# Weight low parts moved from GpSimd to the Vector engine, and the feed-forward product rounding moved to the Scalar engine

A Trainium2 kernel in raw Bass, reviewed for correctness before it was run.

## The reference

~~~python
import math
import jax, jax.numpy as jnp
from jax import lax
import numpy as np
D_MODEL = 1024
BATCH = 1
SEQ = 512
DEPTH = 2
CHUNK = 64
HEAD_DIM = 64
N_HEADS = (D_MODEL // 2) // HEAD_DIM
N_KV_HEADS = N_HEADS // 4
Q_PER_KV = N_HEADS // N_KV_HEADS
ATTN_WIDTH = N_HEADS * HEAD_DIM
KV_WIDTH = N_KV_HEADS * HEAD_DIM
WINDOW = 128
WINDOW_CHUNKS = WINDOW // CHUNK
POOL_WINDOWS = (2, 4, 8, 16)
POOL_GROUPS = len(POOL_WINDOWS)
POOL_WIDTH = D_MODEL // 2
POOL_GROUP_DIM = POOL_WIDTH // POOL_GROUPS
D_FF = ((8 * D_MODEL // 3 + 255) // 256) * 256
IN_WIDTH = ATTN_WIDTH + 2 * KV_WIDTH + POOL_WIDTH + 2 * D_MODEL
ROPE_THETA = 10000.0
EPS = 1e-6
N_ADA = 9
kernel_name = "hybrid_swa_sink_pool_macaron_adaln"
def _rmsnorm(x, g):
    xf = x.astype(jnp.float32)
    y = xf * lax.rsqrt(jnp.mean(xf * xf, axis=-1, keepdims=True) + EPS)
    return (y * g.astype(jnp.float32)).astype(x.dtype)
def _modulate(xn, shift, scale):
    return xn * (1 + scale[:, None, :]) + shift[:, None, :]
def _swiglu(u, w_up, w_down):
    a, b = jnp.split(u @ w_up, 2, axis=-1)
    return (jax.nn.silu(a) * b) @ w_down
def _rope_tables(positions, dtype):
    inv_freq = ROPE_THETA ** (-jnp.arange(0, HEAD_DIM, 2, dtype=jnp.float32) / HEAD_DIM)
    ang = positions.astype(jnp.float32)[..., None] * inv_freq
    return (jnp.cos(ang)[:, :, None, :].astype(dtype),
            jnp.sin(ang)[:, :, None, :].astype(dtype))
def _rope(x, cos, sin):
    half = HEAD_DIM // 2
    x1, x2 = x[..., :half], x[..., half:]
    return jnp.concatenate([x1 * cos - x2 * sin, x2 * cos + x1 * sin], axis=-1)
def _window_attention(q, k, v, sinks):
    B, S = q.shape[0], q.shape[1]
    n_chunks = S // CHUNK
    qc = q.reshape(B, n_chunks, CHUNK, N_KV_HEADS, Q_PER_KV, HEAD_DIM)
    def band(t):
        tc = t.reshape(B, n_chunks, CHUNK, N_KV_HEADS, HEAD_DIM)
        pad = jnp.zeros((B, WINDOW_CHUNKS - 1, CHUNK, N_KV_HEADS, HEAD_DIM), t.dtype)
        tp = jnp.concatenate([pad, tc], axis=1)
        return jnp.concatenate([tp[:, j:j + n_chunks] for j in range(WINDOW_CHUNKS)], axis=2)
    kb, vb = band(k), band(v)
    s = jnp.einsum("bcqhgd,bckhd->bhgcqk", qc, kb).astype(jnp.float32) * (HEAD_DIM ** -0.5)
    key_chunk = jnp.arange(n_chunks)[:, None] + (jnp.arange(WINDOW) // CHUNK)[None, :] - (WINDOW_CHUNKS - 1)
    valid = (key_chunk >= 0)[None, None, None, :, None, :]
    s = jnp.where(valid, s, -jnp.inf)
    sink = sinks.astype(jnp.float32).reshape(1, N_KV_HEADS, Q_PER_KV, 1, 1, 1)
    m = jnp.maximum(jnp.max(s, axis=-1, keepdims=True), sink)
    e = jnp.exp(s - m)
    probs = e / (jnp.sum(e, axis=-1, keepdims=True) + jnp.exp(sink - m))
    o = jnp.einsum("bhgcqk,bckhd->bcqhgd", probs.astype(v.dtype), vb)
    return o.reshape(B, S, ATTN_WIDTH)
def _multiscale_pool(p, w_group, scale):
    B, S = p.shape[0], p.shape[1]
    pf = p.astype(jnp.float32).reshape(B, S, POOL_GROUPS, POOL_GROUP_DIM)
    csum = jnp.cumsum(pf, axis=1)
    pos = jnp.arange(S)
    means = []
    for gi, w in enumerate(POOL_WINDOWS):
        cg = csum[:, :, gi]
        lagged = jnp.pad(cg, ((0, 0), (w, 0), (0, 0)))[:, :S]
        count = jnp.minimum(pos + 1, w).astype(jnp.float32)
        means.append((cg - lagged) / count[None, :, None])
    mixed = (jnp.stack(means, axis=2) - pf).astype(p.dtype)
    y = jnp.einsum("bsgi,gio->bsgo", mixed, w_group).reshape(B, S, POOL_WIDTH)
    return y * scale
def _token_mixing(u, w_in, q_norm_g, k_norm_g, sinks, w_pool_grp, pool_scale,
                  w_attn_o, w_pool_o, w_out, cos, sin):
    B, S = u.shape[0], u.shape[1]
    z = u @ w_in
    i1 = ATTN_WIDTH
    i2 = i1 + KV_WIDTH
    i3 = i2 + KV_WIDTH
    i4 = i3 + POOL_WIDTH
    i5 = i4 + D_MODEL
    q, k, v, p, g_a, g_p = jnp.split(z, [i1, i2, i3, i4, i5], axis=-1)
    q = _rope(_rmsnorm(q.reshape(B, S, N_HEADS, HEAD_DIM), q_norm_g), cos, sin)
    k = _rope(_rmsnorm(k.reshape(B, S, N_KV_HEADS, HEAD_DIM), k_norm_g), cos, sin)
    v = v.reshape(B, S, N_KV_HEADS, HEAD_DIM)
    y_attn = _window_attention(q, k, v, sinks) @ w_attn_o
    y_pool = _multiscale_pool(p, w_pool_grp, pool_scale) @ w_pool_o
    merged = jax.nn.sigmoid(g_a) * y_attn + jax.nn.sigmoid(g_p) * y_pool
    return merged @ w_out
def setup_inputs(seed: int = 0) -> dict:
    key = jax.random.key(seed)
    ks = jax.random.split(key, 20)
    f32 = jnp.float32
    def nrm(k, shape, scale):
        return jax.random.normal(k, shape, f32) * scale
    x = nrm(ks[0], (BATCH, SEQ, D_MODEL), 1.0)
    c = nrm(ks[1], (BATCH, D_MODEL), 1.0)
    start = jax.random.randint(ks[2], (BATCH, 1), 0, 64, dtype=jnp.int32) * CHUNK
    positions = start + jnp.arange(SEQ, dtype=jnp.int32)[None, :]
    return {
        "x": x,
        "c": c,
        "positions": positions,
        "w_ada": nrm(ks[3], (DEPTH, D_MODEL, N_ADA * D_MODEL), 0.5 * D_MODEL ** -0.5),
        "b_ada": nrm(ks[4], (DEPTH, N_ADA * D_MODEL), 0.02),
        "norm_g": 1.0 + nrm(ks[5], (DEPTH, 3, D_MODEL), 0.05),
        "w_ff1_up": nrm(ks[6], (DEPTH, D_MODEL, 2 * D_FF), D_MODEL ** -0.5),
        "w_ff1_down": nrm(ks[7], (DEPTH, D_FF, D_MODEL), D_FF ** -0.5),
        "w_in": nrm(ks[8], (DEPTH, D_MODEL, IN_WIDTH), D_MODEL ** -0.5),
        "q_norm_g": 1.0 + nrm(ks[9], (DEPTH, HEAD_DIM), 0.05),
        "k_norm_g": 1.0 + nrm(ks[10], (DEPTH, HEAD_DIM), 0.05),
        "sinks": nrm(ks[11], (DEPTH, N_HEADS), 0.5),
        "w_pool_grp": nrm(ks[12], (DEPTH, POOL_GROUPS, POOL_GROUP_DIM, POOL_GROUP_DIM), POOL_GROUP_DIM ** -0.5),
        "pool_scale": 1.0 + nrm(ks[13], (DEPTH, POOL_WIDTH), 0.1),
        "w_attn_o": nrm(ks[14], (DEPTH, ATTN_WIDTH, D_MODEL), ATTN_WIDTH ** -0.5),
        "w_pool_o": nrm(ks[15], (DEPTH, POOL_WIDTH, D_MODEL), POOL_WIDTH ** -0.5),
        "w_out": nrm(ks[16], (DEPTH, D_MODEL, D_MODEL), D_MODEL ** -0.5),
        "w_ff2_up": nrm(ks[17], (DEPTH, D_MODEL, 2 * D_FF), D_MODEL ** -0.5),
        "w_ff2_down": nrm(ks[18], (DEPTH, D_FF, D_MODEL), D_FF ** -0.5),
    }
def reference(x, c, positions, w_ada, b_ada, norm_g, w_ff1_up, w_ff1_down, w_in,
              q_norm_g, k_norm_g, sinks, w_pool_grp, pool_scale, w_attn_o, w_pool_o,
              w_out, w_ff2_up, w_ff2_down):
    B = x.shape[0]
    cos, sin = _rope_tables(positions, x.dtype)
    c_act = jax.nn.silu(c)
    for l in range(DEPTH):
        ada = (c_act @ w_ada[l] + b_ada[l]).reshape(B, N_ADA, D_MODEL)
        u = _modulate(_rmsnorm(x, norm_g[l, 0]), ada[:, 0], ada[:, 1])
        x = x + 0.5 * ada[:, 2][:, None, :] * _swiglu(u, w_ff1_up[l], w_ff1_down[l])
        u = _modulate(_rmsnorm(x, norm_g[l, 1]), ada[:, 3], ada[:, 4])
        mix = _token_mixing(u, w_in[l], q_norm_g[l], k_norm_g[l], sinks[l], w_pool_grp[l],
                            pool_scale[l], w_attn_o[l], w_pool_o[l], w_out[l], cos, sin)
        x = x + ada[:, 5][:, None, :] * mix
        u = _modulate(_rmsnorm(x, norm_g[l, 2]), ada[:, 6], ada[:, 7])
        x = x + 0.5 * ada[:, 8][:, None, :] * _swiglu(u, w_ff2_up[l], w_ff2_down[l])
    return x
_drawn_inputs = setup_inputs
def setup_inputs(seed=0):
    import zlib
    import numpy as np
    out = dict(_drawn_inputs(seed))
    spreads = {}
    factors = {'norm_g': 2.914, 'q_norm_g': 8.0, 'k_norm_g': 8.0, 'sinks': 8.0}
    for name, (base, spread) in spreads.items():
        noise = np.random.default_rng([zlib.crc32(name.encode()), seed]).standard_normal(out[name].shape)
        drawn = base * np.exp(spread * noise) if base else spread * noise
        out[name] = __import__('jax').numpy.asarray(drawn.astype(out[name].dtype))
    for name, factor in factors.items():
        out[name] = (out[name] * factor).astype(out[name].dtype)
    return out
~~~

## The kernel before

This version passed the check below.

Parts that the change does not touch are left out, as marked.

~~~python
from contextlib import ExitStack
import numpy as np
import concourse.bass as bass
from concourse import mybir
F32 = mybir.dt.float32
F32R = mybir.dt.float32r
I32 = mybir.dt.int32
ALU = mybir.AluOpType
ACT = mybir.ActivationFunctionType
AX_X = mybir.AxisListType.X
P = 128
D = 1024
S = 512
DEPTH = 2
CHUNK = 64
N_CHUNKS = S // CHUNK
HEAD = 64
N_HEADS = 8
N_KV = 2
QPK = N_HEADS // N_KV
POOL_WINDOWS = (2, 4, 8, 16)
PAD = max(POOL_WINDOWS)
D_FF = 2816
N_ADA = 9
EPS = 1e-6
ROPE_THETA = 10000.0
KT = D // P
JT = S // P
HALF_FT = D_FF // P // 2
ATTN_W = N_HEADS * HEAD
KV_W = N_KV * HEAD
POOL_W = D // 2
Q_OFF, K_OFF = 0, ATTN_W
P_OFF = ATTN_W + 2 * KV_W
GA_OFF = P_OFF + POOL_W
STAGE_SLOTS, BANKS = 3, 5
STAGE_W = HALF_FT * 2 * P
HI_W = HALF_FT * P
AHEAD = 3
FF_TILES = 2 * HALF_FT + KT
FF_LOADS = FF_TILES // 2
T_K, T_V, T_P = 4, 5, 6
T_GA = T_P + len(POOL_WINDOWS)
T_GP = T_GA + KT
T_Y = T_GP + KT
T_OUT = T_Y + 2 * KT
MIX_TILES = T_OUT + KT
MIX_LOADS = ([(t, 2) for t in range(0, T_GA, 2)]
# ... lines 49 to 51 left out
TILES = 4 * FF_TILES + MIX_TILES
LOADS = 4 * FF_LOADS + len(MIX_LOADS)
assert FF_TILES % BANKS == 0 and MIX_TILES % BANKS == 0
assert FF_LOADS % STAGE_SLOTS == 0 and len(MIX_LOADS) % STAGE_SLOTS == 0
LOADED = 64
V_ORDER = (2, 3, 4, 5, 6, 7, 8, 0, 1)
C_ADA, C_NORM, C_POOL, C_QG, C_KG = 0, N_ADA * KT, N_ADA * KT + 3 * KT, N_ADA * KT + 3 * KT + 4, N_ADA * KT + 3 * KT + 5
C_C = C_KG + 1
N_ROWS = C_C + KT
ADA_W = 512
FF_ADA = 3 * KT
MIX_ADA = 3 * 2 * KT
ADA_PIECES = 4 * FF_ADA + MIX_ADA
FF_GROUPS, MIX_GROUPS = 3, 6
ADA_GROUPS = 4 * FF_GROUPS + MIX_GROUPS
FF_STEPS = list(range(FF_ADA))
MIX_STEPS = ([0, 0, 1, 1, 2, 2, 3, 4] + [6, 6] + list(range(7, 13)) + list(range(14, 22))
             + [23, 23, 24, 24, 25, 25, 26, 26] + list(range(29, 37)) + [39, 40, 41, 42, 42, 43, 43, 44])
MIX_SUMS = {5: 0, 22: 2, 28: 3, 38: 4, 46: 5}
MIX_SUM_MIDDLE = {14: 1}
NEWTON = 12
VEC_STEPS = 2 + 3 * 3
FH = S // 2
HX = KT + 1
U_STEPS = 2 * KT
FIRST = AHEAD
OUT_BANKS = 4
QK = (T_K, 0, 1, 2, 3)
ATT0 = T_P + 6
SOFT = 6 * N_CHUNKS
def soft_a(a):
    return 6 * a + 3
K_ID, K_SWAP, K_HEADS, K_FREQ, K_SIGN, K_CNT = 0, P, 2 * P, 2 * P + 2, 2 * P + 3, 2 * P + 4
K_W = K_CNT + len(POOL_WINDOWS) * PAD
# ... lines 86 to 88 left out
ROUND = 12582912.0
SIN_MAX = 3.1415925
# ... lines 91 to 102 left out
def trunk(nc, x, c, positions, w_ada, b_ada, norm_g, w_ff1_up, w_ff1_down, w_in, q_norm_g, k_norm_g,
          sinks, w_pool_grp, pool_scale, w_attn_o, w_pool_o, w_out, w_ff2_up, w_ff2_down, consts, out):
    ctx = ExitStack()
    with ctx:
# ... lines 107 to 133 left out
        LO = HALF_FT - KT
# ... lines 135 to 198 left out
        bank = [ctx.enter_context(nc.psum_tensor(f"bank{i}", [P, S], F32)) for i in range(BANKS)]
        ps5, ps6, ps7 = [ctx.enter_context(nc.psum_tensor(f"ps{i}", [P, S], F32)) for i in (5, 6, 7)]
        def sem(name):
            return ctx.enter_context(nc.semaphore(name))
# ... lines 203 to 265 left out
        stored = sem("stored")
        def tiles_before(l, i, half=0):
            return l * TILES + (0, 2 * FF_TILES, 2 * FF_TILES + MIX_TILES)[i] + half * FF_TILES
        def loads_before(l, i, half=0):
# ... lines 270 to 273 left out
        def adds_before(l, i, half=0):
            return (KT - 2) + l * 5 * (KT - 2) + (0, 2, 3)[i] * (KT - 2) + half * (KT - 2)
        def products_before(l, i, half):
            return l * 4 * HALF_FT + (0, 0, 2)[i] * HALF_FT + half * HALF_FT
        def pieces_before(l, i, half=0):
# ... lines 279 to 283 left out
        CALLS = 9
# ... lines 285 to 288 left out
        DONE = BANKS + 1
        def ff_load_of(n):
            return n // 2, n % 2
        MIX_LOAD_OF = {t + j: (i, j) for i, (t, k) in enumerate(MIX_LOADS) for j in range(k)}
        def depth(kind, n):
            if kind == "ff":
                return KT if n < 2 * HALF_FT or n >= FF_TILES else HALF_FT
            return QPK if T_Y <= n < T_OUT else KT
        def slot_of(kind, n):
            if kind == "ff" or n >= MIX_TILES:
                if kind == "mix":
# ... lines 300 to 305 left out
            return i % STAGE_SLOTS, i // STAGE_SLOTS + 1, j
        def stage_tile(t, kind, n):
            s, _, j = slot_of(kind, n)
            k = depth(kind, n)
            return t[s][:, 0:k * 2 * P].rearrange("p (k c) -> p k c", c=2 * P)[:, :, j * P:(j + 1) * P]
        def hi_tile(n, k):
            return w_hi[n % BANKS][:, 0:k * P].rearrange("p (k c) -> p k c", c=P)
        N_CONSTS = 16 * 10
        N_LATE = 16 * (2 * DEPTH + 1)
        block = ctx.enter_context(nc.Block())
        @block.sync
        def _(sp):
            def ff_half(l, i, half, up, down):
# ... lines 319 to 321 left out
                for n in range(FF_LOADS):
                    s = n % STAGE_SLOTS
                    dst = stage[s][:, :].rearrange("p (k c) -> p k c", c=2 * P)
                    sp.wait_ge(tile_done, tiles_before(l, i, half) + 2 * n - 5 + DONE)
                    if n < HALF_FT:
                        for j in range(2):
# ... lines 328 to 337 left out
                assert sent == FF_ADA
            def ada_piece(l, i, half, a):
                g, k = divmod(a, KT)
                src = w_ada.rearrange("l (k p) n -> l k p n", p=P)
# ... lines 342 to 362 left out
                else:
                    next_layer(bass.ds(half * 3 * ADA_W, ADA_W))
            def mix(l):
                in_v = w_in.rearrange("l (k p) n -> l p k n", p=P)
                ao_v = w_attn_o.rearrange("l (g t p) n -> l g p t n", g=N_KV, p=HEAD)
# ... lines 368 to 370 left out
                for n, (t, k) in enumerate(MIX_LOADS):
# ... lines 372 to 375 left out
                    else:
                        last = sum(MIX_LOADS[n - STAGE_SLOTS]) - 1
                    sp.wait_ge(tile_done, tiles_before(l, 1) + last + DONE)
                    if t < T_K:
                        for j in range(2):
# ... lines 381 to 419 left out
            for s in range(2):
                sp.wait_ge(tile_done, DEPTH * TILES + 2 * s - 5 + DONE)
                sp.dma_start(stage[s][:, 0:KT * 2 * P].rearrange("p (k c) -> p k c", c=2 * P),
                             w_out.rearrange("l (k p) n -> l p k n", p=P)[0, :, :, 0:2 * P]).then_inc(loaded[s], LOADED)
            for t in range(2 * JT):
# ... lines 425 to 432 left out
        def _(pool):
            def low_part(kind, base, n):
                pool.wait_ge(hi_ready, base + n + 1)
                t = stage_tile(stage, kind, n)
                nc.gpsimd.tensor_tensor(stage_tile(w_lo, kind, n), t, hi_tile(n, depth(kind, n)),
                                        ALU.subtract).then_inc(lo_ready, 1)
            def window_sums(l, g):
                pool.wait_ge(mix_read, l * 26 + T_P + g + 1)
                if g:
                    pool.wait_ge(pool_mixed, (l * 4 + g) * 3)
                src = pool_in[g % 2]
                for i in range(g + 1):
                    step = 1 << i
                    done = l * 10 + g * (g + 1) // 2 + i
                    if i:
                        pool.wait_ge(pool_step, done)
                    nc.gpsimd.tensor_tensor(pool_s[i % 2][:, PAD:], src[:, PAD:], src[:, PAD - step:PAD + S - step],
                                            ALU.add).then_inc(pool_step, 1)
                    src = pool_s[i % 2]
            def u_low(l, i):
                for q in range(U_STEPS):
                    h, k = divmod(q, KT)
                    pool.wait_ge(u_hi_ready, (l * 3 + i) * U_STEPS + q + 1)
                    nc.gpsimd.tensor_tensor(u_lo[:, k, h * FH:(h + 1) * FH], u_f[:, q % 4, :],
                                            u_hi[:, k, h * FH:(h + 1) * FH], ALU.subtract).then_inc(u_lo_ready, 1)
            nc.gpsimd.memset(ones[:, :], 1.0).then_inc(pads_zeroed, 1)
            for n in range(1, AHEAD):
                low_part("ff", 0, n)
            with pool.Fori(0, DEPTH) as l:
                u_low(l, 0)
                with pool.Fori(0, 2) as half:
                    for n in range(FF_TILES):
                        low_part("ff", tiles_before(l, 0, half), n + AHEAD)
                u_low(l, 1)
                for n in range(MIX_TILES):
                    low_part("mix", tiles_before(l, 1), n + AHEAD)
                    if n == 1:
                        for t in (*pool_in, *pool_s):
                            nc.gpsimd.memset(t[:, 0:PAD], 0.0).then_inc(pads_zeroed, 1)
                        pool.wait_ge(pads_zeroed, l * 4 + 5)
                    if T_P - 1 <= n < T_P + 3:
                        window_sums(l, n - T_P + 1)
                u_low(l, 2)
                with pool.Fori(0, 2) as half:
                    for n in range(FF_TILES):
                        low_part("ff", tiles_before(l, 2, half), n + AHEAD)
        @block.scalar
        def _(act):
            def round_weights(kind, tiles, loads, n):
                s, count, _ = slot_of(kind, n)
                act.wait_ge(loaded[s], LOADED * (loads + count))
                act.wait_ge(tile_done, tiles + n - BANKS + DONE)
                nc.scalar.activation(hi_tile(n, depth(kind, n)), stage_tile(stage, kind, n), ACT.Copy
                                     ).then_inc(hi_ready, 1)
            def square(x_count, m, adds):
                parts = [(m, slice(0, S))] if m < KT - 1 else [(m, slice(0, FH)), (m + 1, slice(FH, S))]
                for step, frames in parts:
                    act.wait_ge(x_updated, x_count + step + 1)
                    if 1 < m == step:
                        act.wait_ge(squares_added, adds + m - 1)
                    nc.scalar.activation((squares if m else sq_sum)[:, frames], x_t[:, m, frames], ACT.Square
                                         ).then_inc(squared, 1)
            def round_u(l, i):
                for q in range(U_STEPS):
                    h, k = divmod(q, KT)
                    act.wait_ge(u_f_ready, (l * 3 + i) * U_STEPS + q + 1)
                    nc.scalar.activation(u_hi[:, k, h * FH:(h + 1) * FH], u_f[:, q % 4, :], ACT.Copy
                                         ).then_inc(u_hi_ready, 1)
            def ff_half(l, i, half):
                tiles, loads = tiles_before(l, i, half), loads_before(l, i, half)
                for n in range(FF_TILES):
                    round_weights("ff", tiles, loads, n + AHEAD)
                    if n < 2 * HALF_FT and n % 2 == 0:
                        j = n // 2
                        act.wait_ge(tile_done, tiles + n + DONE)
                        if j >= 2:
                            act.wait_ge(product_ready, products_before(l, i, half) + j - 1)
                        nc.scalar.activation(silu[:, j % 2, :], bank[n % BANKS][:, :], ACT.Silu
                                             ).then_inc(silu_ready, 1)
                    if n >= 2 * HALF_FT:
                        square(x_before(l, i, half), n - 2 * HALF_FT, adds_before(l, i, half))
            def attend(l, a):
                if 1 <= a <= N_CHUNKS:
                    act.wait_ge(probs_turned, l * N_CHUNKS + a)
                    nc.scalar.activation(probs_t[:, :], ps6[:, :], ACT.Copy).then_inc(probs_kept, 1)
                if a < N_CHUNKS:
                    keys = slice(0, CHUNK) if a == 0 else slice(0, 2 * CHUNK)
                    act.wait_ge(soft_step, l * SOFT + soft_a(a))
                    for b in range(4):
                        nc.scalar.activation(probs[a % 2][:, b, keys], ps5[:, b * P:(b + 1) * P][:, keys], ACT.Exp,
                                             scale=HEAD ** -0.5, bias=neg_max[:, a % 2, b:b + 1],
                                             accum_out=e_sum[:, a % 2, b:b + 1]).then_inc(exp_ready, 1)
                    nc.scalar.activation(e_sink[:, a % 2, :], sink_d[:, a % 2, :], ACT.Exp).then_inc(exp_ready, 1)
            def mix(l):
                tiles, loads = tiles_before(l, 1), loads_before(l, 1)
                for n in range(MIX_TILES):
                    if not T_P <= n < T_Y:
                        round_weights("mix", tiles, loads, n + AHEAD)
                    if n == T_P:
                        for h in range(2):
                            act.wait_ge(v_turned, l * 2 + h + 1)
                            nc.scalar.activation(v_win[:, 4 * h:4 * h + 4, :].rearrange("p c d -> p (c d)"),
                                                 (ps6, ps7)[h][:, :], ACT.Copy).then_inc(v_kept, 1)
                    if n < 5:
                        act.wait_ge(mix_read, l * 26 + n + 1)
# ... lines 538 to 540 left out
                    if T_GA <= n < T_Y:
                        g = n - T_GA
                        act.wait_ge(tile_done, tiles + n + DONE)
                        dst = gate_a[:, g, :] if g < KT else gate_p[g - KT][:, :]
                        if 3 <= g < KT:
# ... lines 546 to 550 left out
                    if T_P <= n < T_Y:
                        round_weights("mix", tiles, loads, n + AHEAD)
                    if n >= T_OUT:
                        square(x_before(l, 1), n - T_OUT, adds_before(l, 1))
# ... lines 555 to 582 left out
            nc.scalar.activation(cos_t[:, :], angle[:, :], ACT.Sin, scale=0.5).then_inc(act_step, 1)
            for n in range(AHEAD):
                s, count, _ = slot_of("ff", n)
                act.wait_ge(loaded[s], LOADED * count)
                nc.scalar.activation(hi_tile(n, KT), stage_tile(stage, "ff", n), ACT.Copy).then_inc(hi_ready, 1)
            with act.Fori(0, DEPTH) as l:
                round_u(l, 0)
                with act.Fori(0, 2) as half:
                    ff_half(l, 0, half)
                round_u(l, 1)
                mix(l)
                round_u(l, 2)
                with act.Fori(0, 2) as half:
                    ff_half(l, 2, half)
            for t in range(1, 2 * JT, 2):
                h, j = divmod(t, JT)
                act.wait_ge(turned, KT + t + 1)
                nc.scalar.activation(out_rows[:, j, h * D // 2:(h + 1) * D // 2], bank[t % OUT_BANKS][:, :], ACT.Copy
                                     ).then_inc(turned_kept_act, 1)
        @block.vector
        def _(dve):
            def rsqrt_step(count, src, columns, over, step):
                v, y, t = nw_v[:, columns], nw_y[:, columns], nw_t[:, columns]
                if step:
                    dve.wait_ge(newton, count + step)
                if step == 0:
                    ins = nc.vector.tensor_scalar(v, src, 1.0 / over, EPS, ALU.mult, ALU.add)
                elif step == 1:
                    ins = nc.vector.tensor_scalar(y.bitcast(I32), v.bitcast(I32), 1, None, ALU.logical_shift_right)
                elif step == 2:
                    ins = nc.vector.tensor_scalar(y.bitcast(I32), y.bitcast(I32), -1.0, float(0x5F3759DF),
                                                  ALU.mult, ALU.add)
                elif step % 3 == 0:
                    ins = nc.vector.tensor_tensor(t, y, y, ALU.mult)
                elif step % 3 == 1:
                    ins = nc.vector.scalar_tensor_tensor(t, t, -0.5, v, ALU.mult, ALU.mult)
                else:
                    ins = nc.vector.scalar_tensor_tensor(y, t, 1.5, y, ALU.add, ALU.mult)
                ins.then_inc(newton, 1)
            def vectors(l, i):
                count = l * VEC_STEPS + 2 + i * 3
                first = (3 * i - 2) % N_ADA * KT
                dve.wait_ge(ada_added, groups_before(l, i) + 1)
                both = shift_b[:, i, :, :].rearrange("p v k -> p (v k)")
                dve.wait_ge(vec_step, count)
                nc.vector.tensor_tensor(both, ada_sum[:, first:first + 2 * KT], lay[:, C_ADA + first:C_ADA + first + 2 * KT],
                                        ALU.add).then_inc(vec_step, 1)
                dve.wait_ge(vec_step, count + 1)
                nc.vector.scalar_tensor_tensor(scale[:, i, :], shift_b[:, i, 1, :], 1.0,
                                               lay[:, C_NORM + i * KT:C_NORM + (i + 1) * KT], ALU.add, ALU.mult
                                               ).then_inc(vec_step, 1)
                nc.vector.memset(ada_sum[:, first - KT:first + 2 * KT], 0.0).then_inc(vec_step, 1)
            def make_gate(l, i, half):
                at = 3 * i * KT
                count = 10 * l + (0, 4, 6)[i] + 2 * half
                dve.wait_ge(ada_added, groups_before(l, i) + 3)
                nc.vector.tensor_tensor(gate_v[:, :], ada_sum[:, at:at + KT], lay[:, C_ADA + at:C_ADA + at + KT], ALU.add
                                        ).then_inc(gate_step, 1)
                dve.wait_ge(gate_step, count + 1)
                nc.vector.tensor_scalar(gate[:, i, :], gate_v[:, :], 0.5, None, ALU.mult).then_inc(gate_step, 1)
                dve.wait_ge(gate_step, count + 2)
# ... lines 644 to 650 left out
            def normalise(l, i):
                base = (l * 3 + i) * U_STEPS
                def divide(q):
                    h, k = divmod(q, KT)
                    if k == 0:
                        dve.wait_ge(rstd_spread, (l * 3 + i) * 2 + h + 1)
                    if q >= 4:
                        dve.wait_ge(u_f_ready, base + q - 3)
                    frames = slice(h * FH, (h + 1) * FH)
                    nc.vector.tensor_tensor(xn[:, q % 4, :], x_t[:, k, frames], (ps6, ps7)[h][:, frames], ALU.mult
                                            ).then_inc(xn_ready, 1)
                def full(q):
                    h, k = divmod(q, KT)
                    dve.wait_ge(xn_ready, base + q + 1)
                    if q >= 4:
                        dve.wait_ge(u_lo_ready, base + q - 3)
                    nc.vector.tensor_scalar(u_f[:, q % 4, :], xn[:, q % 4, :], scale[:, i, k:k + 1],
                                            shift_b[:, i, 0, k:k + 1], ALU.mult, ALU.add).then_inc(u_f_ready, 1)
# ... lines 669 to 680 left out
                full(U_STEPS - 1)
            def update_x(l, i, half, m, n, tiles):
                x_count, adds = x_before(l, i, half), adds_before(l, i, half)
                def update(product, frames):
                    nc.vector.scalar_tensor_tensor(x_t[:, m, frames], product[:, frames], gate[:, i, m:m + 1],
                                                   x_t[:, m, frames], ALU.mult, ALU.add).then_inc(x_updated, 1)
                if m < KT - 1:
                    dve.wait_ge(tile_done, tiles + n + DONE)
                    update(bank[n % BANKS], slice(0, S))
                    if m >= 2:
# ... lines 691 to 695 left out
                stats(first_call(l, i, half), sums_before(l, i, half) + 1, 0)
                dve.wait_ge(tile_done, tiles + n + DONE)
                update(bank[n % BANKS], slice(FH, S))
            def add_squares(x_count, m, adds):
# ... lines 700 to 702 left out
                nc.vector.tensor_tensor(sq_sum[:, :], sq_sum[:, :], squares[:, :], ALU.add).then_inc(squares_added, 1)
            def ada_piece(l, i, half, a):
                count, k = pieces_before(l, i, half), a % KT
                dve.wait_ge(ada_in[a % 2], 16 * (l * (ADA_PIECES // 2) + (0, FF_ADA, FF_ADA + MIX_ADA // 2)[i]
                                                 + half * (FF_ADA // 2) + a // 2 + 1))
                c_k = c_act[:, k:k + 1]
                if k == 0:
                    dve.wait_ge(ada_reduced, groups_before(l, i, half) + a // KT + 1)
                    nc.vector.tensor_scalar(ada_acc[:, :], ada_stage[a % 2][:, :], c_k, None, ALU.mult
                                            ).then_inc(ada_used, 1)
                else:
                    dve.wait_ge(ada_used, count + a + 2)
                    nc.vector.scalar_tensor_tensor(ada_acc[:, :], ada_stage[a % 2][:, :], c_k, ada_acc[:, :],
                                                   ALU.mult, ALU.add).then_inc(ada_used, 1)
            def ada_group(l, i, half, g):
                count = groups_before(l, i, half) + g
                dve.wait_ge(ada_reduced, count + 2)
                s = ada_sum[:, bass.ds(3 * i * KT + 4 * g + half * 12, 4)]
                nc.vector.tensor_tensor(s, s, ps7[:, 0:4], ALU.add).then_inc(ada_added, 1)
            def ff_half(l, i, half):
                tiles = tiles_before(l, i, half)
                count = products_before(l, i, half)
                for n in range(FF_TILES):
                    if n < 2 * HALF_FT and n % 2 == 1:
                        j = n // 2
                        dve.wait_ge(silu_ready, count + j + 1)
                        dve.wait_ge(tile_done, tiles + n + DONE)
                        if j:
                            dve.wait_ge(h_lo_ready, count + j)
                        nc.vector.tensor_tensor(prod[:, j % 2, :], silu[:, j % 2, :], bank[n % BANKS][:, :], ALU.mult
                                                ).then_inc(product_ready, 1)
                        dve.wait_ge(product_ready, count + j + 1)
                        nc.vector.tensor_copy(h_hi[:, j, :], prod[:, j % 2, :]).then_inc(h_hi_ready, 1)
                        dve.wait_ge(h_hi_ready, count + j + 1)
                        nc.vector.tensor_tensor(h_lo[:, j, :], prod[:, j % 2, :], h_hi[:, j, :], ALU.subtract
                                                ).then_inc(h_lo_ready, 1)
                    if n >= 2 * HALF_FT:
                        update_x(l, i, half, n - 2 * HALF_FT, n, tiles)
                    if n and n % 8 == 0 and n // 8 <= FF_GROUPS:
                        ada_group(l, i, half, n // 8 - 1)
                    if n == 18:
                        make_gate(l, i, half)
                    if n < FF_ADA:
                        ada_piece(l, i, half, n)
            def read_tile(tiles, n, dst):
                dve.wait_ge(tile_done, tiles + n + DONE)
                nc.vector.tensor_copy(dst, bank[n % BANKS][:, :]).then_inc(mix_read, 1)
            def widen_rstd(l, i):
                if i:
                    dve.wait_ge(qk_spread, l * 5 + i)
                nc.vector.tensor_copy(rstd_b[:, :].rearrange("p (j c) -> p j c", c=HEAD),
                                      nw_y[:, 8 * QK[i]:8 * QK[i] + 8].unsqueeze(2).to_broadcast([P, 8, HEAD])
                                      ).then_inc(rstd_copied, 1)
            def norm_qk(l, i):
                dve.wait_ge(qk_spread, l * 5 + i + 1)
                g = C_KG if QK[i] == T_K else C_QG
                raw = qk_raw[:, QK[i], :]
                nc.vector.scalar_tensor_tensor(raw, ps6[:, :], lay[:, g:g + 1], raw, ALU.mult, ALU.mult
                                               ).then_inc(qk_normed, 1)
            def rope(l, i):
                count = l * 15 + 3 * i
                if i:
                    dve.wait_ge(rope_step, count)
                dve.wait_ge(qk_swapped, l * 5 + i + 1)
# ... lines 767 to 779 left out
            def pool_mix(l, g):
# ... lines 781 to 784 left out
                nc.vector.scalar_tensor_tensor(own[:, 2 * PAD:], s[:, 2 * PAD:], 1.0 / POOL_WINDOWS[g],
                                               own[:, 2 * PAD:], ALU.mult, ALU.subtract).then_inc(pool_mixed, 1)
                dve.wait_ge(pool_mixed, count + 2)
                nc.vector.tensor_tensor(own[:, PAD:2 * PAD], edge[:, :], own[:, PAD:2 * PAD], ALU.subtract
                                        ).then_inc(pool_mixed, 1)
            def pool_out(l, g):
# ... lines 791 to 794 left out
                dve.wait_ge(pool_y_step, count + 1)
                nc.vector.tensor_copy(h_hi[:, 4 + g, :], pool_y[:, :]).then_inc(pool_y_step, 1)
                dve.wait_ge(pool_y_step, count + 2)
                nc.vector.tensor_tensor(h_lo[:, LO + 4 + g, :], pool_y[:, :], h_hi[:, 4 + g, :], ALU.subtract
                                        ).then_inc(pool_y_step, 1)
            def attend(l, a):
# ... lines 801 to 813 left out
                if a >= 2:
# ... lines 815 to 817 left out
                    for g in range(N_KV):
                        r = slice(g * HEAD, (g + 1) * HEAD)
                        o = ps7[r, g * 256:(g + 1) * 256].rearrange("p (t q) -> p t q", q=CHUNK)
                        dst = h_hi[r, 0:QPK, ch * CHUNK:(ch + 1) * CHUNK]
                        nc.vector.tensor_copy(dst, o).then_inc(attn_step, 1)
                        dve.wait_ge(attn_step, count + 2 * g + 1)
                        nc.vector.tensor_tensor(h_lo[r, LO:LO + QPK, ch * CHUNK:(ch + 1) * CHUNK], o, dst, ALU.subtract
                                                ).then_inc(attn_step, 1)
                if a < N_CHUNKS:
# ... lines 827 to 834 left out
                    nc.vector.tensor_tensor(p, p, inv_den[:, :].unsqueeze(2).to_broadcast([P, 4, w]), ALU.mult
                                            ).then_inc(soft_step, 1)
            def merged(l, n, tiles):
                m, which = divmod(n - T_Y, 2)
                count = (l * KT + m) * 4
                dve.wait_ge(tile_done, tiles + n + DONE)
                if which == 0:
                    if m == 0:
                        dve.wait_ge(gate_read, (l + 1) * 2 * KT)
                    else:
                        dve.wait_ge(merge_step, count)
                    nc.vector.scalar_tensor_tensor(merge[:, 0, :], gate_a[:, m, :], 1.0, bank[n % BANKS][:, :],
                                                   ALU.add, ALU.mult).then_inc(mix_read, 1)
                    return
                nc.vector.scalar_tensor_tensor(merge[:, 1, :], gate_p[m][:, :], 1.0, bank[n % BANKS][:, :],
                                               ALU.add, ALU.mult).then_inc(mix_read, 1)
                dve.wait_ge(mix_read, l * 26 + 10 + (n - T_Y) + 1)
                nc.vector.tensor_tensor(merge[:, 0, :], merge[:, 0, :], merge[:, 1, :], ALU.add).then_inc(merge_step, 2)
                dve.wait_ge(merge_step, count + 2)
                nc.vector.tensor_copy(u_hi[:, m, :], merge[:, 0, :]).then_inc(merge_step, 1)
                dve.wait_ge(merge_step, count + 3)
                nc.vector.tensor_tensor(u_lo[:, m, :], merge[:, 0, :], u_hi[:, m, :], ALU.subtract
                                        ).then_inc(merge_step, 1)
            def mix(l):
                tiles = tiles_before(l, 1)
                for n in range(MIX_TILES):
                    if T_P + 2 <= n <= T_P + 5:
                        pool_mix(l, n - T_P - 2)
                    if T_P + 1 <= n <= T_P + 4:
                        rope(l, n - T_P - 1)
                        norm_qk(l, n - T_P)
                        if n - T_P + 1 < 5:
                            widen_rstd(l, n - T_P + 1)
                    if n in MIX_SUM_MIDDLE:
                        ada_group(l, 1, 0, MIX_SUM_MIDDLE[n])
                    if n == 0:
                        nc.vector.memset(k_rot[HEAD:, 0, :], 0.0)
                        nc.vector.memset(k_rot[0:HEAD, 1, :], 0.0)
                    if n == T_Y:
                        make_gate(l, 1, 0)
                    if n < 5:
                        read_tile(tiles, n, qk_raw[:, n, :])
                    if n == T_V:
                        read_tile(tiles, n, v_t[:, :])
                        ada_group(l, 1, 0, MIX_SUMS[n])
                        dve.wait_ge(qk_summed, (l + 1) * 5)
                        for step in range(NEWTON):
                            rsqrt_step(newton_before(CALLS * l + 5), ps5[:, 0:40], slice(0, 40), HEAD, step)
                        dve.wait_ge(newton, newton_before(CALLS * l + 6))
                        widen_rstd(l, 0)
                    if T_P <= n < T_P + 4:
                        if n == T_P:
                            dve.wait_ge(pads_zeroed, l * 4 + 5)
                        if n >= T_P + 2:
                            dve.wait_ge(pool_grouped, l * 4 + n - T_P - 1)
                        read_tile(tiles, n, pool_in[n % 2][:, PAD:])
                    if n == T_P:
                        norm_qk(l, 0)
# ... lines 893 to 911 left out
            def angles():
# ... lines 913 to 920 left out
                dve.wait_ge(setup_step, DEPTH + 3)
                nc.vector.tensor_scalar(turns[:, :], turns[:, :], ROUND, None, ALU.subtract).then_inc(setup_step, 1)
                for i, part in enumerate((TWO_PI_1, TWO_PI_2, TWO_PI_3)):
                    dve.wait_ge(setup_step, DEPTH + 4 + i)
# ... lines 925 to 965 left out
            nc.vector.tensor_scalar(cos_t[:, :], cos_t[:, :], -2.0, 1.0, ALU.mult, ALU.add).then_inc(setup_step, 1)
            dve.wait_ge(hi_ready, 1)
            nc.vector.tensor_tensor(stage_tile(w_lo, "ff", 0), stage_tile(stage, "ff", 0), hi_tile(0, KT), ALU.subtract
                                    ).then_inc(lo_ready, 1)
            dve.wait_ge(first_reduced, 1)
            nc.vector.tensor_copy(ada_sum[:, (N_ADA - 2) * KT:], ps7[:, 0:2 * KT]).then_inc(ada_added, 1)
# ... lines 972 to 991 left out
        def _(pe):
            mm = nc.tensor.matmul
            def tile(kind, base, n, rhs_hi, rhs_lo, before=None, middle=None):
                k_n = depth(kind, n)
                hi, lo = hi_tile(n, k_n), stage_tile(w_lo, kind, n)
                pe.wait_ge(hi_ready, base + n + 1)
                pe.wait_ge(lo_ready, base + n + 1)
                for k in range(k_n):
                    if before:
# ... lines 1001 to 1007 left out
            def u_parts():
                return lambda k: u_hi[:, k, :], lambda k: u_lo[:, k, :]
            def last_tile(kind, base, n, rhs_hi, rhs_lo, stats_of):
                k_n = depth(kind, n)
                hi, lo = hi_tile(n, k_n), stage_tile(w_lo, kind, n)
                pe.wait_ge(hi_ready, base + n + 1)
                pe.wait_ge(lo_ready, base + n + 1)
                for h in range(2):
                    frames = slice(h * FH, (h + 1) * FH)
# ... lines 1017 to 1034 left out
            def norm_spread(l, i, h):
# ... lines 1036 to 1041 left out
                last.then_inc(rstd_spread, 1)
            def first_tiles(l, i, kind, base, half_after):
                pe.wait_ge(x_updated, x_before(l, i) - 3)
                pe.wait_ge(hi_ready, base + FIRST)
                pe.wait_ge(lo_ready, base + FIRST)
                for h in range(2):
                    frames = slice(h * FH, (h + 1) * FH)
                    for k in range(KT):
# ... lines 1050 to 1061 left out
                        if h == 0 and k == half_after:
                            norm_spread(l, i, 1)
            def norm(l, i, kind):
                norm_spread(l, i, 0)
                norm_sum(x_before(l, i), adds_before(l, i), 1)
# ... lines 1067 to 1073 left out
            def ff_half(l, i, half):
# ... lines 1075 to 1077 left out
                def one(n):
                    if n < BANKS:
                        pe.wait_ge(x_updated, x_count + n - BANKS + n // (BANKS - 1))
                    elif n - BANKS < 2 * HALF_FT:
                        pe.wait_ge(product_ready, count + (n - BANKS) // 2 + 1)
                    else:
                        pe.wait_ge(x_updated, x_count + n - BANKS - 2 * HALF_FT + 1)
                    if n < 2 * HALF_FT:
                        tile("ff", base, n, *u_parts())
                    elif n < FF_TILES - 1:
                        tile("ff", base, n, lambda k: h_hi[:, k, :], lambda k: h_lo[:, k, :],
                             before=(lambda k: pe.wait_ge(h_lo_ready, count + k + 1)) if n == 2 * HALF_FT else None)
                    else:
                        last_tile("ff", base, n, lambda k: h_hi[:, k, :], lambda k: h_lo[:, k, :],
# ... lines 1092 to 1135 left out
            def attend(l, a):
# ... lines 1137 to 1152 left out
                if a < N_CHUNKS:
# ... lines 1154 to 1163 left out
                    last.then_inc(scored, 1)
            def mix(l):
                base, x_count = tiles_before(l, 1), x_before(l, 1)
                for n in range(FIRST, MIX_TILES):
# ... lines 1168 to 1268 left out
INPUTS = ["x", "c", "positions", "w_ada", "b_ada", "norm_g", "w_ff1_up", "w_ff1_down", "w_in", "q_norm_g",
          "k_norm_g", "sinks", "w_pool_grp", "pool_scale", "w_attn_o", "w_pool_o", "w_out", "w_ff2_up", "w_ff2_down"]
def kernel(**inputs):
# ... lines 1272 to 1276 left out
    args = [nc.dram_tensor(name, a.shape, mybir.dt.from_np(a.dtype), kind="ExternalInput").ap()
            for name, a in arrays.items()]
    out = nc.dram_tensor("out", (1, S, D), F32, kind="ExternalOutput").ap()
# ... lines 1280 to 1283 left out
~~~

## The change

The change takes the weight-residual subtractions out of GpSimd's steady loops and runs them on the Vector engine, three tiles ahead of use, where a two-input elementwise op is faster. GpSimd keeps the start-up tiles, the `u` residuals and the pooling window sums. To make room on the Vector engine, the rounding copy of each SwiGLU product into `h_hi` goes to the Scalar engine. On odd tiles the ada piece runs between the product and its residual, so that the Vector engine has work while it waits for that copy.

~~~diff
--- before.py
+++ after.py
@@ -459,24 +459,17 @@
             for n in range(1, AHEAD):
                 low_part("ff", 0, n)
             with pool.Fori(0, DEPTH) as l:
                 u_low(l, 0)
-                with pool.Fori(0, 2) as half:
-                    for n in range(FF_TILES):
-                        low_part("ff", tiles_before(l, 0, half), n + AHEAD)
                 u_low(l, 1)
                 for n in range(MIX_TILES):
-                    low_part("mix", tiles_before(l, 1), n + AHEAD)
                     if n == 1:
                         for t in (*pool_in, *pool_s):
                             nc.gpsimd.memset(t[:, 0:PAD], 0.0).then_inc(pads_zeroed, 1)
                         pool.wait_ge(pads_zeroed, l * 4 + 5)
                     if T_P - 1 <= n < T_P + 3:
                         window_sums(l, n - T_P + 1)
                 u_low(l, 2)
-                with pool.Fori(0, 2) as half:
-                    for n in range(FF_TILES):
-                        low_part("ff", tiles_before(l, 2, half), n + AHEAD)
         @block.scalar
         def _(act):
             def round_weights(kind, tiles, loads, n):
                 s, count, _ = slot_of(kind, n)
@@ -508,8 +501,14 @@
                         if j >= 2:
                             act.wait_ge(product_ready, products_before(l, i, half) + j - 1)
                         nc.scalar.activation(silu[:, j % 2, :], bank[n % BANKS][:, :], ACT.Silu
                                              ).then_inc(silu_ready, 1)
+                    if n < 2 * HALF_FT and n % 2 == 1:
+                        j = n // 2
+                        act.wait_ge(product_ready, products_before(l, i, half) + j + 1)
+                        if j:
+                            act.wait_ge(h_lo_ready, products_before(l, i, half) + j)
+                        nc.scalar.activation(h_hi[:, j, :], prod[:, j % 2, :], ACT.Copy).then_inc(h_hi_ready, 1)
                     if n >= 2 * HALF_FT:
                         square(x_before(l, i, half), n - 2 * HALF_FT, adds_before(l, i, half))
             def attend(l, a):
                 if 1 <= a <= N_CHUNKS:
@@ -618,8 +617,13 @@
                     ins = nc.vector.scalar_tensor_tensor(t, t, -0.5, v, ALU.mult, ALU.mult)
                 else:
                     ins = nc.vector.scalar_tensor_tensor(y, t, 1.5, y, ALU.add, ALU.mult)
                 ins.then_inc(newton, 1)
+            def low_part(kind, base, n):
+                dve.wait_ge(hi_ready, base + n + 1)
+                t = stage_tile(stage, kind, n)
+                nc.vector.tensor_tensor(stage_tile(w_lo, kind, n), t, hi_tile(n, depth(kind, n)),
+                                        ALU.subtract).then_inc(lo_ready, 1)
             def vectors(l, i):
                 count = l * VEC_STEPS + 2 + i * 3
                 first = (3 * i - 2) % N_ADA * KT
                 dve.wait_ge(ada_added, groups_before(l, i) + 1)
@@ -722,18 +726,19 @@
             def ff_half(l, i, half):
                 tiles = tiles_before(l, i, half)
                 count = products_before(l, i, half)
                 for n in range(FF_TILES):
+                    low_part("ff", tiles, n + AHEAD)
                     if n < 2 * HALF_FT and n % 2 == 1:
                         j = n // 2
                         dve.wait_ge(silu_ready, count + j + 1)
                         dve.wait_ge(tile_done, tiles + n + DONE)
                         if j:
                             dve.wait_ge(h_lo_ready, count + j)
                         nc.vector.tensor_tensor(prod[:, j % 2, :], silu[:, j % 2, :], bank[n % BANKS][:, :], ALU.mult
                                                 ).then_inc(product_ready, 1)
-                        dve.wait_ge(product_ready, count + j + 1)
-                        nc.vector.tensor_copy(h_hi[:, j, :], prod[:, j % 2, :]).then_inc(h_hi_ready, 1)
+                        if n < FF_ADA:
+                            ada_piece(l, i, half, n)
                         dve.wait_ge(h_hi_ready, count + j + 1)
                         nc.vector.tensor_tensor(h_lo[:, j, :], prod[:, j % 2, :], h_hi[:, j, :], ALU.subtract
                                                 ).then_inc(h_lo_ready, 1)
                     if n >= 2 * HALF_FT:
@@ -741,9 +746,9 @@
                     if n and n % 8 == 0 and n // 8 <= FF_GROUPS:
                         ada_group(l, i, half, n // 8 - 1)
                     if n == 18:
                         make_gate(l, i, half)
-                    if n < FF_ADA:
+                    if n < FF_ADA and n % 2 == 0:
                         ada_piece(l, i, half, n)
             def read_tile(tiles, n, dst):
                 dve.wait_ge(tile_done, tiles + n + DONE)
                 nc.vector.tensor_copy(dst, bank[n % BANKS][:, :]).then_inc(mix_read, 1)
@@ -857,8 +862,9 @@
                                         ).then_inc(merge_step, 1)
             def mix(l):
                 tiles = tiles_before(l, 1)
                 for n in range(MIX_TILES):
+                    low_part("mix", tiles, n + AHEAD)
                     if T_P + 2 <= n <= T_P + 5:
                         pool_mix(l, n - T_P - 2)
                     if T_P + 1 <= n <= T_P + 4:
                         rope(l, n - T_P - 1)
~~~

## The check

The check is the build for the chip, then a run in the instruction-level simulator with its race detector on. The run must end, and the outputs must be finite and agree with the reference within bounds. The ways it can end:

A. it passes
B. a data race: two accesses to the same memory (SBUF, PSUM or DRAM) that nothing orders, a PSUM bank conflict among them
C. a semaphore race: a wait that different increments can meet, or an increment or clear that is not ordered with a wait and can change what the wait sees
D. deadlock or hang: instructions wait on each other for ever, whether the build finds the cycle, the simulator stops, or the run times out
E. NaN or inf turns up in an output or on the way
F. wrong values: finite, but they differ from the reference by more than the check allows
G. a read of memory that was never written or still holds another tile's data, or an access out of bounds
H. the build refuses the kernel: no space, an operand or instruction that the hardware rules do not allow, or a check of the builder such as low-precision accumulation
I. the chip stops the program with an error

## The review, before the run

Constants: `HALF_FT` = 2816/128/2 = 11, so `2 * HALF_FT` = 22. `FF_TILES` = 30, `FF_ADA = 3 * KT` = 24, `AHEAD` = 3, `BANKS` = 5.

**Ada pieces per half (least trusted).** Before the change, `if n < FF_ADA: ada_piece(l, i, half, n)` ran for n = 0..23, which is 24 pieces.
- The even call, `if n < FF_ADA and n % 2 == 0`, now covers 0, 2, ..., 22, which is 12 pieces.
- The odd call sits inside `if n < 2 * HALF_FT and n % 2 == 1`, so it covers 1, 3, ..., 21, which is 11 pieces.
- n = 23 is odd and below `FF_ADA`, but not below 22. Neither branch takes it. The inner test `if n < FF_ADA` never excludes anything, because n ≤ 21 there.

Piece 23 is the last k of group 2 (`a // KT` = 2, k = 7), and `ada_used` ends each half one short.
- `ada_group(l, i, half, 2)` runs at n = 24 and waits `dve.wait_ge(ada_reduced, count + 2)`.
- PE's reduction code is not shown, but it must wait for all eight pieces of the group before it reads `ada_acc`. That count never comes, so PE stops, then DVE, then ACT and SP behind them.
- A looser PE wait would not save the run. In the next half, piece a = 1 waits `dve.wait_ge(ada_used, count + a + 2)`, where `count` assumes 24 pieces per half. DVE would then wait on its own missing increment.

The stop comes in layer 0, block 0, half 0, before any mixing code runs.

**`h_hi` on ACT.**
- ACT waits `product_ready` j+1, DVE waits `h_hi_ready` j+1 before `h_lo`, and PE waits `h_lo_ready`. PE's read of `h_hi` is therefore ordered through DVE.
- `prod[j % 2]` is rewritten only after `h_lo_ready` covers j-1, which implies that ACT's read of j-2 is finished.
- Rewriting `h_hi` in half 1 follows the previous half's last tile. ACT's round of tile 4 waits `tile_done` for tile -1.
- There is no cycle: DVE issues the product before it waits for `h_hi_ready`.

**`low_part` on DVE.**
- Tile n+3 needs `hi_ready`, which ACT raises at the top of its iteration n. From DVE, the work before that needs at most the product of iteration n-1, which DVE has already issued.
- In the down tiles, ACT's `square(m-1)` needs DVE's previous iteration only.
- `w_lo` slot reuse: tile n+3 overwrites tile n-3. The round already waited for tile n-2, so PE has finished with the slot.
- `lo_ready` has two producers only at start-up; in steady state DVE alone raises it. GpSimd's tiles 1 and 2 precede its `u_low`, and `normalise` waits on `u_lo_ready`. DVE's tile 3 therefore follows them, and PE's first wait for 3 is met only by tiles 0, 1 and 2.
- The subtraction's operands and dtypes match the DVE start-up tile, so the build should accept it.

**SP order.** DVE iteration n now needs load (n+3)//2 before it consumes piece n. This cycles if SP sends piece 2m+1 before load m+1. The schedule is not shown, and the result would again be a hang.

**Mix.**
- For `T_P <= n < T_Y`, ACT rounds tile n+3 at the end of its iteration, after any attention work there. DVE now asks for that tile at the start of its iteration. If ACT's `attend` waits for a `soft_step` that DVE makes in the same n, this is a second cycle. The call sites are partly hidden.
- GpSimd's pad memsets lost a wait through `hi_ready`. They still follow `u_low(l, 1)`, which follows the last feed-forward update. `window_sums` keeps its `mix_read` and `pool_mixed` waits.

**Numerics.** Copying on ACT rounds as it does for `w_hi`. Without the hang, the missing piece would give a wrong ada vector, but the exact semaphore counts stop the run first.

Chances: A 2%, B 2%, C 1%, D 92%, E 0.5%, F 1.5%, G 0.5%, H 0.5%, I 0%.

Forecast: D

## The result

The version deadlocked.

~~~text
DeadlockException: Deadlock detected!
simulate(): machine quiescent with 6 timeline(s) still parked — deadlock:
  core 0 I-12275: parked on SemWait { wait: SyncWait { sync_type: semaphore, id: 127, ant_name: Some("tile_done"), wait_mode: sem_ge_reg, wait_value: None, wait_reg: Some("SP_tmp_189") }, receive_overhead_ns: 0 }
  core 0 I-12612: parked on SemWait { wait: SyncWait { sync_type: semaphore, id: 146, ant_name: Some("ada_reduced"), wait_mode: sem_ge_reg, wait_value: None, wait_reg: Some("DVE_tmp_4982") }, receive_overhead_ns: 11 }
  core 0 I-2509: parked on SemWait { wait: SyncWait { sync_type: semaphore, id: 140, ant_name: Some("u_hi_ready"), wait_mode: sem_ge_reg, wait_value: None, wait_reg: Some("Pool_tmp_2506") }, receive_overhead_ns: 35 }
  core 0 I-2511: parked on DeviceAcquire { device: Engine { engine: Pool, component: WAIT_STAGE }, role: OTHER, parts: DeviceParts { mask: 65535, mode: 0 } }
  core 0 I-3128: parked on SemWait { wait: SyncWait { sync_type: semaphore, id: 132, ant_name: Some("x_updated"), wait_mode: sem_ge_reg, wait_value: None, wait_reg: Some("Activation_tmp_3124") }, receive_overhead_ns: 4 }
  core 0 I-8679: parked on SemWait { wait: SyncWait { sync_type: semaphore, id: 145, ant_name: Some("ada_used"), wait_mode: sem_ge_reg, wait_value: None, wait_reg: Some("PE_tmp_8675") }, receive_overhead_ns: 12 }
  Core 0: DVE waits for PE, PE waits for DVE.
  The program has branches, so an instruction said to be still to come may never run.
  Core 0: DVE is stuck at I-12612 (FusedRegOps, just before kernel.py:725): ada_reduced (Sem146) is 3 and must be >= 4. PE I-8144 (Matmult, kernel.py:1078) adds 1 on each pass of its loop, and PE is stuck in that loop at I-8679; 11 more instructions would add to it.
  Core 0: PE is stuck at I-8679 (RegisterAlu, just before kernel.py:1078): ada_used (Sem145) is 25 and must be >= 26. DVE I-4579 (TensorScalarPtr, kernel.py:715) adds 1 on each pass of its loop, and DVE is stuck in that loop at I-12612; 93 more instructions would add to it.
  Core 0: SP is stuck at I-12275 (FusedRegOps, just before kernel.py:328): tile_done (Sem127) is 30 and must be >= 31. PE I-7816 (Matmult, kernel.py:1064) adds 1 on each pass of its loop, and PE is stuck in that loop at I-8679; 115 more instructions would add to it.
  Core 0: ACT is stuck at I-3128 (RegisterAlu, just before kernel.py:486): x_updated (Sem132) is 12 and must be >= 13. DVE I-4948 (TensorScalarPtr, kernel.py:689) adds 1 on each pass of its loop, and DVE is stuck in that loop at I-12612; 26 more instructions would add to it.
[cut]
~~~

## The repair

A later version passed the same check. Against the failing version:

~~~diff
--- before.py
+++ after.py
@@ -499,20 +499,18 @@
                         j = n // 2
                         act.wait_ge(tile_done, tiles + n + DONE)
                         if j >= 2:
                             act.wait_ge(product_ready, products_before(l, i, half) + j - 1)
                         nc.scalar.activation(silu[:, j % 2, :], bank[n % BANKS][:, :], ACT.Silu
                                              ).then_inc(silu_ready, 1)
                     if n < 2 * HALF_FT and n % 2 == 1:
                         j = n // 2
                         act.wait_ge(product_ready, products_before(l, i, half) + j + 1)
-                        if j:
-                            act.wait_ge(h_lo_ready, products_before(l, i, half) + j)
                         nc.scalar.activation(h_hi[:, j, :], prod[:, j % 2, :], ACT.Copy).then_inc(h_hi_ready, 1)
                     if n >= 2 * HALF_FT:
                         square(x_before(l, i, half), n - 2 * HALF_FT, adds_before(l, i, half))
             def attend(l, a):
                 if 1 <= a <= N_CHUNKS:
                     act.wait_ge(probs_turned, l * N_CHUNKS + a)
                     nc.scalar.activation(probs_t[:, :], ps6[:, :], ACT.Copy).then_inc(probs_kept, 1)
                 if a < N_CHUNKS:
                     keys = slice(0, CHUNK) if a == 0 else slice(0, 2 * CHUNK)
@@ -741,19 +739,19 @@
                         dve.wait_ge(h_hi_ready, count + j + 1)
                         nc.vector.tensor_tensor(h_lo[:, j, :], prod[:, j % 2, :], h_hi[:, j, :], ALU.subtract
                                                 ).then_inc(h_lo_ready, 1)
                     if n >= 2 * HALF_FT:
                         update_x(l, i, half, n - 2 * HALF_FT, n, tiles)
                     if n and n % 8 == 0 and n // 8 <= FF_GROUPS:
                         ada_group(l, i, half, n // 8 - 1)
                     if n == 18:
                         make_gate(l, i, half)
-                    if n < FF_ADA and n % 2 == 0:
+                    if n < FF_ADA and (n % 2 == 0 or n >= 2 * HALF_FT):
                         ada_piece(l, i, half, n)
             def read_tile(tiles, n, dst):
                 dve.wait_ge(tile_done, tiles + n + DONE)
                 nc.vector.tensor_copy(dst, bank[n % BANKS][:, :]).then_inc(mix_read, 1)
             def widen_rstd(l, i):
                 if i:
                     dve.wait_ge(qk_spread, l * 5 + i)
                 nc.vector.tensor_copy(rstd_b[:, :].rearrange("p (j c) -> p j c", c=HEAD),
                                       nw_y[:, 8 * QK[i]:8 * QK[i] + 8].unsqueeze(2).to_broadcast([P, 8, HEAD])
@@ -857,19 +855,20 @@
                 nc.vector.tensor_tensor(merge[:, 0, :], merge[:, 0, :], merge[:, 1, :], ALU.add).then_inc(merge_step, 2)
                 dve.wait_ge(merge_step, count + 2)
                 nc.vector.tensor_copy(u_hi[:, m, :], merge[:, 0, :]).then_inc(merge_step, 1)
                 dve.wait_ge(merge_step, count + 3)
                 nc.vector.tensor_tensor(u_lo[:, m, :], merge[:, 0, :], u_hi[:, m, :], ALU.subtract
                                         ).then_inc(merge_step, 1)
             def mix(l):
                 tiles = tiles_before(l, 1)
                 for n in range(MIX_TILES):
-                    low_part("mix", tiles, n + AHEAD)
+                    if not T_P <= n < T_Y:
+                        low_part("mix", tiles, n + AHEAD)
                     if T_P + 2 <= n <= T_P + 5:
                         pool_mix(l, n - T_P - 2)
                     if T_P + 1 <= n <= T_P + 4:
                         rope(l, n - T_P - 1)
                         norm_qk(l, n - T_P)
                         if n - T_P + 1 < 5:
                             widen_rstd(l, n - T_P + 1)
                     if n in MIX_SUM_MIDDLE:
                         ada_group(l, 1, 0, MIX_SUM_MIDDLE[n])
@@ -904,18 +903,20 @@
                     if n == ATT0:
                         dve.wait_ge(pool_grouped, (l + 1) * 4)
                         nc.vector.memset(probs[0][:, :, CHUNK:], 0.0).then_inc(probs_zeroed, 1)
                     if ATT0 <= n < ATT0 + N_CHUNKS + 2:
                         attend(l, n - ATT0)
                     if T_Y <= n < T_OUT:
                         merged(l, n, tiles)
                     if n >= T_OUT:
                         update_x(l, 1, 0, n - T_OUT, n, tiles)
+                    if T_P <= n < T_Y:
+                        low_part("mix", tiles, n + AHEAD)
                     if n in MIX_SUMS and n != T_V:
                         ada_group(l, 1, 0, MIX_SUMS[n])
                     for a, step in enumerate(MIX_STEPS):
                         if step == n:
                             ada_piece(l, 1, 0, a)
             def angles():
                 dve.wait_ge(late_in, N_LATE)
                 nc.vector.tensor_copy(angle[:, :], pos_i[:, :]).then_inc(setup_step, 1)
                 dve.wait_ge(setup_step, DEPTH + 1)
~~~

## Which parts matter

Each of these was run through the same check:

- the repair without its part at lines 508 to 509 (from `if j:`) of the failing version: passed the check
- the repair without its part at lines 866 to 866 (from `low_part("mix", tiles, n + AHEAD)`) of the failing version: failed with a data race ("RaceCondition: Single-core race (core 0) / READ(stage1_50) without proper synchronization with prior op WRITE(w_lo1_53) which is DVE instruction #400, but this READ is only synchronized with DVE instructions through #399. / Prior Instruction I-5464 : DVE TensorTensor wait:S[hi_ready]>=R[DVE_tmp_5384] out=[dt.float32r@w_lo1_53_set+128:[[2816, 128], [256, 8], [1, 128]]] in=[dt.float32@stage1_50_set+128:[[2816, 128], [256, 8], [1, 128]], dt.float32r@w_hi4_59_set:[[1408, 128], [1, 1024]]] op=AluOpType.subtract  update:S[lo_ready]++1")
- only the part of the repair at lines 508 to 509 (from `if j:`) of the failing version: deadlocked, as before
- only the part of the repair at lines 750 to 750 (from `if n < FF_ADA and n % 2 == 0:`) of the failing version: deadlocked, as before
- only the part of the repair at lines 866 to 866 (from `low_part("mix", tiles, n + AHEAD)`) of the failing version: deadlocked, as before
- only the part of the repair at lines 913 to 913 (from `if n in MIX_SUMS and n != T_V:`) of the failing version: deadlocked, as before

## Why

**The fault.** Each feed-forward half must consume `FF_ADA` = 24 ada pieces, numbered 0 to 23. Before the change, `if n < FF_ADA:` issued one piece on each of n = 0..23.

The change split that call in two:
- Even pieces keep the old place, under `if n < FF_ADA and n % 2 == 0:`. That is 12 pieces, 0 to 22.
- Odd pieces moved inside `if n < 2 * HALF_FT and n % 2 == 1:`. `2 * HALF_FT` is 22, so that is 11 pieces, 1 to 21.

Tile n = 23 satisfies neither branch, so piece 23, the eighth of group 2, is never issued.

**The counts.** `ada_piece` waits for `count + a + 2`, so `ada_used` starts the first half at 2. Two plus 23 pieces is 25, and PE needs 2 + 24 = 26. The tool reports exactly "is 25 and must be >= 26".

DVE stops in `ada_group` with g = 2, at n = 24, on `dve.wait_ge(ada_reduced, count + 2)`. With no groups before, that is 4, and the tool reports 3.

In PE's order, the wait on `ada_used` stands before the matmul at kernel.py:1078, which raises `ada_reduced`. In DVE's order, the next instruction that raises `ada_used` is piece 0 of the following half, after the `ada_group` where DVE stands. So DVE waits for PE's matmul, and PE waits for a piece that lies behind DVE's own wait.

The other counts place the same trip. `tile_done` 30 is tile 24 plus `DONE` = 6. ACT waits for the fourth `x_updated` of the half, which DVE issues at n = 25. SP waits for 31, the first load of half 1 (30 - 5 + 6). These engines are stuck as a consequence. Pool is parked on `u_hi_ready`; its explanation is cut off.

**The repair.** `if n < FF_ADA and (n % 2 == 0 or n >= 2 * HALF_FT):` issues piece 23 at n = 23, ahead of `ada_group` at n = 24. This is a true cure, because the missing work is done.

It is not sufficient. With only that part, the kernel still deadlocked. The repair without the part at 508 to 509, which is this line plus the parts at 866 and 913, passed. So the change held a second deadlock, removed by moving `low_part` behind the `attend`, `merged` and `update_x` calls of DVE's trip for `T_P <= n < T_Y`.

In that range ACT calls `round_weights` for tile n + 3 late in its trip, after the gate code, while the failing DVE code waited for that tile's `hi_ready` at the start of its own. If ACT's `attend(l, a)` runs in the same trip as DVE's and ahead of that rounding, ACT waits for a `soft_step` that DVE issues later in that trip. DVE meanwhile waits for a rounding that ACT issues after its attention work. That reading fits the printed waits, but ACT's call site is left out and no message is printed for that run.

The parts at 866 and 913 are one move. Without 866, both calls run for each tile in the range, so `w_lo` is written twice and `lo_ready` counts too far. That variant failed with a data race whose prior write is a `low_part` into `w_lo1`.

Removing ACT's `if j:` wait on `h_lo_ready` has nothing to do with the failure. The repair passed without that part.

**Not settled.** The evidence does not show exactly where the second deadlock stops. The parts at 866 and 913 together, without 750, were not run; by the counts, the first stop would remain.

## On a chip

It would hang on a chip too: the piece that raises `ada_used` is missing from the program, so PE's and DVE's waits can never be met. This rests on the code's counts, on the waits in the tool message and on the Trainium skill page "Debugging Trainium Hangs", which lists unsatisfiable semaphore waits as a cause of hangs and describes the execute timing out; no chip run is shown.

## The review in hindsight

The review named the right letter and the right cause. The deciding step was to list which n each of the two calls covers: "n = 23 is odd and below `FF_ADA`, but not below 22. Neither branch takes it." It then placed the stop at `ada_group` with g = 2 in layer 0, half 0, and the tool's values of 3 against 4 and 25 against 26 agree.

It inferred PE's wait on all eight pieces without seeing the code, and backed the inference with DVE's own wait `dve.wait_ge(ada_used, count + a + 2)` in the next half.

The suspicion that DVE's early `low_part` in the mix forms "a second cycle" also agrees with the runs: restoring piece 23 alone still deadlocked, and adding the move of that call passed. The review left it conditional, which was fair because ACT's call sites are left out. The suspicion about SP's order did not materialise: the repaired version keeps the feed-forward `low_part` at the top of the trip and passes.

## What to carry to other kernels

When one call under one loop condition is split into several branches, list the trips each branch takes and check that together they cover the old set exactly once. Here two different bounds, 22 and 24, dropped a single trip. When work moves to another engine's queue, compare its place in the new trip with the place where its producer runs, since a wait at the top of a trip can block the instruction that the producer itself needs. After the first deadlock is repaired, look for a second: curing the missing piece alone did not let this kernel finish.
